# A change to a kernel

A Trainium2 kernel in raw Bass. Each change is traced through the code before it is run; then its result is given, and at the end why.

## The inputs

From the reference program:

~~~python
D_MODEL = 1024
BATCH = 1
SEQ = 2048
DEPTH = 1
DEC_BATCH = 8
DEC_SEQ = 4
PAST_LEN = 16384
PAGE_SIZE = 128
N_META = 16
D_MIX = D_MODEL
D_POOL = D_MIX // 2
D_REC = D_MIX - D_POOL
POOL_WINDOWS = (2, 4, 8, 16)
N_POOL_GROUPS = len(POOL_WINDOWS)
POOL_GROUP = D_POOL // N_POOL_GROUPS
POOL_BUF = max(POOL_WINDOWS) - 1
REC_HEAD_F = 128
N_REC_HEADS = D_REC // REC_HEAD_F
REC_HEAD_I = D_REC // N_REC_HEADS
REC_CHUNK = 64
D_FF = 2816
CONV_W = 3
D_IN = D_POOL + 4 * D_REC
EPS = 1e-6
kernel_name = 'hymba_pool_hgrn2_convffn_step'
_drawn_inputs = setup_inputs
def setup_inputs(seed: int = 0) -> dict:
    key = jax.random.key(seed)
    ks = jax.random.split(key, 21)
    nrm = lambda k, shape, s: jax.random.normal(k, shape, jnp.float32) * s
    return {
        'x_prompt': nrm(ks[0], (BATCH, SEQ, D_MODEL), 1.0),
        'x_sample': nrm(ks[1], (DEC_BATCH, DEC_SEQ, D_MODEL), 1.0),
        'state_pool': nrm(ks[2], (DEPTH, DEC_BATCH, POOL_BUF, D_POOL), 1.0),
        'state_rec': nrm(ks[3], (DEPTH, DEC_BATCH, N_REC_HEADS, REC_HEAD_F, REC_HEAD_I), 0.3),
        'state_conv': nrm(ks[4], (DEPTH, DEC_BATCH, CONV_W - 1, D_FF), 1.0),
        'meta_tokens': nrm(ks[5], (N_META, D_MODEL), 1.0),
        'norm1_g': 1.0 + nrm(ks[6], (DEPTH, D_MODEL), 0.02),
        'w_in': nrm(ks[7], (DEPTH, D_MODEL, D_IN), D_MODEL ** -0.5),
        'w_pool': nrm(ks[8], (DEPTH, N_POOL_GROUPS, POOL_GROUP, POOL_GROUP), POOL_GROUP ** -0.5),
        'pool_scale': 1.0 + nrm(ks[9], (DEPTH, D_POOL), 0.02),
        'lb_raw': nrm(ks[10], (DEPTH, D_REC), 0.1),
        'rec_norm_g': 1.0 + nrm(ks[11], (DEPTH, REC_HEAD_I), 0.02),
        'w_out': nrm(ks[12], (DEPTH, D_MIX, D_MODEL), D_MIX ** -0.5),
        'norm2_g': 1.0 + nrm(ks[13], (DEPTH, D_MODEL), 0.02),
        'w_a': nrm(ks[14], (DEPTH, D_MODEL, D_FF), D_MODEL ** -0.5),
        'w_b': nrm(ks[15], (DEPTH, D_MODEL, D_FF), D_MODEL ** -0.5),
        'conv_w': nrm(ks[16], (DEPTH, CONV_W, D_FF), CONV_W ** -0.5),
        'conv_b': nrm(ks[17], (DEPTH, D_FF), 0.01),
        'w_down': nrm(ks[18], (DEPTH, D_FF, D_MODEL), D_FF ** -0.5),
        'final_g': 1.0 + nrm(ks[19], (D_MODEL,), 0.02),
    }
def setup_inputs(seed=0):
    import zlib
    import numpy as np
    out = dict(_drawn_inputs(seed))
    spreads = {}
    factors = {'meta_tokens': 4.452,
     'pool_scale': 5.268,
     'rec_norm_g': 6.982,
     'norm2_g': 2.751,
     'conv_b': 8.0,
     'final_g': 2.843}
    for name, (base, spread) in spreads.items():
        noise = np.random.default_rng([zlib.crc32(name.encode()), seed]).standard_normal(out[name].shape)
        drawn = base * np.exp(spread * noise) if base else spread * noise
        out[name] = __import__('jax').numpy.asarray(drawn.astype(out[name].dtype))
    for name, factor in factors.items():
        out[name] = (out[name] * factor).astype(out[name].dtype)
    return out
~~~

## The kernel

This version passes the check below. Parts that the changes do not touch are left out, as marked.

~~~python
from contextlib import ExitStack, contextmanager
import numpy as np
import concourse.bass as bass
from concourse import mybir
F32 = mybir.dt.float32
F32R = mybir.dt.float32r
ALU = mybir.AluOpType
ACT = mybir.ActivationFunctionType
P = 128
D_MODEL = 1024
SEQ = 2048
DEC_BATCH = 8
# ... lines 13 to 22 left out
HEAD = N_META + SAMPLES
SEQS = 1 + DEC_BATCH
BLOCK = 512
BLOCKS = SEQ // BLOCK
TILES = BLOCK // P
WIDE = HEAD + BLOCK
CUT = HEAD + BLOCK // 2
FRONT, BACK = slice(0, CUT), slice(CUT, WIDE)
# ... lines 31 to 33 left out
UNITS = 96
U_F, U_Q, U_V, U_U, U_GATE, U_OUT, U_UP, U_DOWN = 0, 4, 8, 12, 16, 20, 28, 72
# ... lines 36 to 41 left out
FIRST_HALF_BANKS = (5, 6, 7, 4, 0)
# ... lines 43 to 54 left out
C_HMASK = C_RESET + WIDE
# ... lines 56 to 59 left out
def shape_tables():
# ... lines 61 to 68 left out
    reset = np.ones(WIDE, np.float32)
# ... lines 70 to 72 left out
    t[:, C_RESET:C_RESET + WIDE] = reset
# ... lines 74 to 85 left out
class Order:
    def __init__(self, engine, sem):
        self.engine, self.sem, self.base, self.n = engine, sem, 0, 0
    def mark(self, instruction):
        instruction.then_inc(self.sem, 1)
        self.n += 1
# ... lines 92 to 101 left out
def trunk_step(nc, x_prompt, x_sample, state_pool, state_rec, state_conv, meta_tokens, vectors, w_in, w_pool,
               w_out, w_a, w_b, w_down, final_g, tables,
               y_prompt, y_sample, pool_prompt, rec_prompt, conv_prompt, pool_sample, rec_sample, conv_sample):
    with ExitStack() as ctx:
        def sb(name, shape, dt=F32):
            return ctx.enter_context(nc.sbuf_tensor(name, shape, dt))
        def sem(name):
            return ctx.enter_context(nc.semaphore(name))
        h_hi = sb("h_hi", [P, KD, WIDE], F32R)
        h_lo = sb("h_lo", [P, KD, WIDE], F32R)
        x_tok = sb("x_tok", [P, TILES + 1, D_MODEL])
        with nc.sbuf_tensor("w_raw", [P, 4, 2, UNIT], F32) as w_raw:
            pass
        w_both = sb("w_both", [P, 4, 2, UNIT], F32R)
        w_lo = w_both[:, :, 0, :]
        w_hi = w_both[:, :, 1, :]
        w_split = nc.dram_tensor("w_split", [UNITS, P, 2 * UNIT], F32, kind="Internal").ap()
        with nc.sbuf_tensor("pooled", [P, HEADS, WIDE], F32) as pooled:
            pass
        act_hi = sb("act_hi", [P, 2, WIDE], F32R)
        act_lo = sb("act_lo", [P, 2, WIDE], F32R)
        tab = sb("tab", [P, C_END])
        vec = sb("vec", [P, V_END])
        wp = sb("wp", [P, HEADS, P])
        state = sb("state", [P, HEADS, P])
        conv_hist = sb("conv_hist", [P, FT, 2])
        u_hist = sb("u_hist", [P, HEADS, POOL_BUF])
        norms = sb("norms", [P, 4, TILES + 1])
        sumsq, var, rstd, rtmp = (norms[:, i, :] for i in range(4))
        osumsq = sb("osumsq", [P, TILES + 1, HEADS])
        ovar = sb("ovar", [P, (TILES + 1) * HEADS])
        orstd = sb("orstd", [P, (TILES + 1) * HEADS])
        ortmp = sb("ortmp", [P, (TILES + 1) * HEADS])
# ... lines 135 to 140 stand in the diff
        ident = tab[:, C_IDENT:C_IDENT + P]
        masks = tab[:, C_MASK:C_MASK + (1 + LEVELS) * P]
        reset = tab[:, C_RESET:C_RESET + WIDE]
        hmasks = tab[0:HEAD, C_HMASK:C_HMASK + (1 + HEAD_LEVELS) * HEAD]
        gain = [vec[:, V_N1:V_N1 + KD], vec[:, V_N2:V_N2 + KD]]
        def part(at, *shape):
# ... lines 147 to 161 left out
        q_t = part(0, HEADS, WIDE)
        k_t = part(2240, HEADS, WIDE)
        g_t = part(4480, HEADS, WIDE)
# ... lines 165 to 167 left out
        f_u = part(11840, 2, WIDE)
        f_low = part(12960, 2, WIDE)
        f_r = part(14080, 2, WIDE)
        f_one = part(19008, 2, WIDE)
        f_lb = part(20128, 2, WIDE)
# ... lines 173 to 197 left out
        acts = part(0, FT, WIDE)
# ... lines 199 to 209 left out
        w_hi_ready, w_ready, unit_done = sem("w_hi_ready"), sem("w_ready"), sem("unit_done")
# ... lines 211 to 218 left out
        hx_loaded, fg_loaded = sem("hx_loaded"), sem("fg_loaded")
        dve_order, act_order = sem("dve_order"), sem("act_order")
        setup_t, vec_ready, lb_exp, setup_done = sem("setup_t"), sem("vec_ready"), sem("lb_exp"), sem("setup_done")
        squared, hsquared, var_ready, guess_ready = sem("squared"), sem("hsquared"), sem("var_ready"), sem("guess_ready")
        xn_ready, hxn_ready, xt_done, hxt_done = sem("xn_ready"), sem("hxn_ready"), sem("xt_done"), sem("hxt_done")
# ... lines 224 to 230 stand in the diff
            sem("pooled_ready"), sem("pool_done"), sem("pool_hi"), sem("pool_taken"))
        pool_in_t, pool_in_taken, u_rows_t, u_rows_ready = (
            sem("pool_in_t"), sem("pool_in_taken"), sem("u_rows_t"), sem("u_rows_ready"))
        dec_ready, dec_exp, kd_ready, eg_ready, qe_ready, lv_ready = (
            sem("dec_ready"), sem("dec_exp"), sem("kd_ready"), sem("eg_ready"), sem("qe_ready"), sem("lv_ready"))
# ... lines 236 to 266 left out
        def win(w):
            return slice(w * P, (w + 1) * P)
        def main(t):
            return slice(HEAD + P * t, HEAD + P * (t + 1))
        def f_bank(head, hd):
            return 4 + head
        def two_banks(head):
            return f_bank(head, 1), head
# ... lines 275 to 278 left out
        def up_main(early, r, ab):
            front, back = up_banks(early, r, ab)
            if early:
                return [(ps[:, front, HEAD:CUT], slice(0, BLOCK // 2)), (ps[:, back, HEAD:CUT], slice(BLOCK // 2, BLOCK))]
            return [(ps[:, front:front + 2, HEAD:CUT], slice(0, BLOCK))]
# ... lines 284 to 301 left out
        def exponent(engine, b, h, i):
            g = g_t[:, h, HEAD:WIDE]
# ... lines 304 to 315 left out
        def _(sp):
# ... lines 317 to 321 left out
            def unit(b, slot, u, fours, dst, src, kept=None):
                if not (isinstance(b, int) and isinstance(u, int) and u < 4):
                    sp.wait_ge(unit_done, b * UNITS + u - 3)
                    if isinstance(b, int):
                        sp.wait_ge(split_stored[slot], 16 * fours)
                    elif isinstance(u, int) and u < 4:
                        sp.wait_ge(split_stored[slot], 16 * (UNITS // 4))
# ... lines 329 to 344 left out
            def body(b):
                for s in range(4):
                    unit(b, s, U_F + s, U_F // 4, raw(s, KD), w_in_t[:, :, 1024 + s * P:1024 + (s + 1) * P])
# ... lines 348 to 372 left out
                for n in range(2):
                    cols = slice(n * 512, (n + 1) * 512)
                    for j in range(2):
                        for s in range(4):
                            unit(b, s, U_DOWN + 12 * n + 4 * j + s, U_DOWN // 4 + 3 * n + j, raw(s, 2),
                                 wdown[:, 8 * j + 2 * s:8 * j + 2 * s + 2, cols])
# ... lines 379 to 389 left out
                    for s in range(4):
                        k = (16, 18, 20, 20)[s]
                        unit(b, s, U_DOWN + 12 * n + 8 + s, U_DOWN // 4 + 3 * n + 2, raw(s, 2), wdown[:, k:k + 2, cols])
# ... lines 393 to 411 left out
            for s in range(2, 4):
                keep(s, UNITS - 4 + s)
# ... lines 414 to 427 left out
        def _(pool):
# ... lines 429 to 445 left out
            for j in range(U_OUT // 4, UNITS // 4):
# ... lines 447 to 450 left out
        def _(pe):
# ... lines 452 to 455 left out
            def weights(b, u, s, fours):
                if isinstance(b, int):
                    pe.wait_ge(w_ready, u + 1)
                else:
                    pe.wait_ge(w_loaded[s], 16 * (UNITS // 4 * b + fours + 1))
            def wslot(s, k):
                return [w[:, s, :].rearrange("p (k n) -> p k n", k=k) for w in (w_hi, w_lo)]
            def features(s, out, cols):
                w = wslot(s, KD)
                for k in range(KD):
                    last = three(out, (w[0][:, k, :], w[1][:, k, :]), (h_hi[:, k, cols], h_lo[:, k, cols]),
# ... lines 467 to 506 left out
            def feature_tile(b, u, banks):
# ... lines 508 to 512 left out
                last.then_inc(unit_done, 1)
# ... lines 514 to 516 left out
            def token_tiles(b, u0, banks, hbank, hd, units=range(4)):
                for i in units:
                    weights(b, u0 + i, (u0 + i) % 4, (u0 + i) // 4)
                    w = wslot((u0 + i) % 4, 2)
                    for kk in range(2):
                        for t in range(TILES + hd):
                            cols = main(t) if t < TILES else slice(0, HEAD)
                            out = ps[:, banks[t], :] if t < TILES else ps[0:HEAD, hbank, :]
                            last = token_product(out, cols, 2 * i + kk, kk, w)
                    last.then_inc(unit_done, 1)
# ... lines 527 to 530 left out
            def out_by_token(b):
# ... lines 532 to 535 left out
                for i in range(2):
# ... lines 537 to 544 left out
                    last.then_inc(unit_done, 1)
                y_transposes(b, 0)
                pe.wait_ge(s_ready, 16 * b + 16)
                for i in range(2):
# ... lines 549 to 553 left out
                    last.then_inc(unit_done, 1)
# ... lines 555 to 562 left out
                for s in range(4):
                    for t in range(2, TILES):
                        last = product(s // 2, t, 2 + s % 2, s)
                    last.then_inc(unit_done, 1)
# ... lines 567 to 576 left out
            def first_out():
# ... lines 578 to 585 left out
                for i in range(2, 4):
                    for kk in range(2):
                        last = token_product(ps[0:HEAD, bank(0, TILES), :], slice(0, HEAD), 2 * i + kk, kk, wslot(i, 2))
                    last.then_inc(unit_done, 1)
            def first_out_and_norm():
                def product(t, i):
                    out, cols = (ps[:, FIRST_HALF_BANKS[t], :], main(t)) if t < TILES else (
                        ps[0:HEAD, FIRST_HALF_BANKS[t], :], slice(0, HEAD))
                    for kk in range(2):
                        last = token_product(out, cols, 2 * i + kk, kk, wslot(i, 2))
# ... lines 596 to 605 left out
                for i in range(4):
                    for t in range(2, TILES):
                        last = product(t, i)
                    last.then_inc(unit_done, 1)
# ... lines 610 to 618 left out
            def attention(b, hd):
                def scores(i):
                    h, w, n = i // TILES, i % TILES, 16 * b + i
                    if i == 0:
                        pe.wait_ge(g_ready, 4 * b + HEADS)
# ... lines 624 to 699 left out
            def pool_product(b, hd, g):
                pe.wait_ge(pooled_ready, 4 * b + g + 1)
                if hd:
                    pe.wait_ge(*((pool_taken, g) if g else (gate_taken, 4)))
                    nc.tensor.matmul(ps[:, 6, 0:CUT], wp[:, g, :], pooled[:, g, FRONT], start=True, stop=True)
                    nc.tensor.matmul(ps[:, 7, HEAD:CUT], wp[:, g, :], pooled[:, g, BACK], start=True,
# ... lines 706 to 711 left out
                nc.tensor.matmul(ps[:, 6 + g % 2, :], wp[:, g, :], pooled[:, g, HEAD:WIDE], start=True,
# ... lines 713 to 757 left out
                    pe.wait_ge(hof_ready, h + 1)
                    nc.tensor.transpose(ps[0:HEAD, 4, 0:P], o_feat, ident).then_inc(ho_done, 1)
            def body(b, hd):
                if not hd:
                    pe.wait_ge(h_ready, 2 * (8 * b + TILES))
# ... lines 763 to 768 stand in the diff
                        pe.wait_ge(x2_ready, 8 * b)
                    feature_tile(b, i, i % 4 if i >= 4 else f_bank(i, 0))
# ... lines 771 to 776 stand in the diff
                    pe.wait_ge(small_loaded, 16)
                    pe.wait_ge(pool_state_loaded, 16)
                    for g in range(HEADS):
                        last = nc.tensor.transpose(ps[:, 3, g * 120:(g + 1) * 120],
                                                   pool_rows[0:120, g * P:(g + 1) * P], ident[0:120, 0:120])
                    last.then_inc(pool_in_t, 1)
# ... lines 783 to 818 left out
            def up(b, hd):
                def first_pair():
                    n = 8 * b + 4
                    pe.wait_ge(h_ready, 2 * (n + 2))
                    for m in range(4):
                        r, ab = m // 2, m % 2
                        weights(b, U_UP + m, m, U_UP // 4)
                        features(m, ps[:, 2 * ab + r, 0:BLOCK // 2], slice(HEAD, HEAD + BLOCK // 2))
# ... lines 827 to 829 left out
                    for m in range(4):
                        features(m, ps[:, 2 * (m % 2) + m // 2, BLOCK // 2:BLOCK], slice(HEAD + BLOCK // 2, WIDE)).then_inc(
                            unit_done, 1)
                def pair(j):
                    for r in range(2):
# ... lines 835 to 838 left out
                        features(2 * r, ps[:, r, :], MAIN).then_inc(unit_done, 1)
                        weights(b, u + 1, 2 * r + 1, U_UP // 4 + j)
                        pe.wait_ge(act_ready, n - 1)
                        features(2 * r + 1, ps[:, 2 + r, :], MAIN).then_inc(unit_done, 1)
                def head_first():
# ... lines 844 to 848 left out
                    for m in range(4):
                        pe.wait_ge(w_ready, U_UP + m + 1)
                        high_features(m, ps[:, fronts[m], 0:CUT], FRONT)
# ... lines 852 to 855 left out
                    for m in range(4):
                        low_features(m, ps[:, fronts[m], 0:CUT], FRONT)
# ... lines 858 to 864 left out
                    for m in range(4):
                        if m == 3:
                            pe.wait_ge(hist_ready, 1)
                        high_features(m, ps[:, backs[m], HEAD:CUT], BACK)
                        pe.wait_ge(h_ready, 2 * (4 + TILES))
                        low_features(m, ps[:, backs[m], HEAD:CUT], BACK).then_inc(unit_done, 1)
                def head_pair(j):
                    for r in range(2):
# ... lines 873 to 876 left out
                        features_wide(2 * r, *up_banks(False, r, 0)).then_inc(unit_done, 1)
# ... lines 878 to 880 left out
                        features_wide(2 * r + 1, *up_banks(False, r, 1)).then_inc(unit_done, 1)
# ... lines 882 to 899 left out
            def down(b, hd):
                for n in range(2):
                    def ktile(i, kk, slot, wk, first, fin):
                        d = 2 * FT * b + FT * n + 2 * i + kk
                        pe.wait_ge(act_lo_ready, d + 1)
                        for t in range(TILES + hd):
                            if n and hd and first and t == 3:
                                pe.wait_ge(x2_ready, 8 * b + 2)
                            cols = main(t) if t < TILES else slice(0, HEAD)
                            out = ps[:, down_bank(n, t, hd), :] if t < TILES else ps[0:HEAD, down_bank(n, t, hd), :]
                            last = three(out, (act_hi[:, kk, cols], act_lo[:, kk, cols]),
                                         [w[:, slot, wk * 512:(wk + 1) * 512] for w in (w_hi, w_lo)], first, fin)
                        return last
                    def pair(i, slot, first):
                        weights(b, U_DOWN + 12 * n + i, slot, U_DOWN // 4 + 3 * n + i // 4)
                        ktile(i, 0, slot, 0, first, False).then_inc(act0_used, 1)
                        ktile(i, 1, slot, 1, False, False).then_inc(unit_done, 1)
# ... lines 917 to 937 left out
                    for kk in range(2):
                        weights(b, U_DOWN + 12 * n + 10 + kk, 2 + kk, U_DOWN // 4 + 3 * n + 2)
                        ktile(10, kk, 2 + kk, kk, False, kk == 1).then_inc(unit_done, 1)
            def first_gates():
# ... lines 942 to 948 left out
                for h in range(HEADS):
                    weights(0, U_F + h, h, U_F // 4)
                    high_features(h, ps[:, two_banks(h)[0], 0:CUT], FRONT)
# ... lines 952 to 955 left out
                for h in range(HEADS):
                    low_features(h, ps[:, two_banks(h)[0], 0:CUT], FRONT)
                pe.wait_ge(h_hi_ready, 2 * TILES)
                pe.wait_ge(t32_ready, 2 * TILES)
                for h in range(HEADS):
                    high_features(h, ps[:, two_banks(h)[1], HEAD:CUT], BACK)
                    pe.wait_ge(h_ready, 2 * TILES)
                    low_features(h, ps[:, two_banks(h)[1], HEAD:CUT], BACK).then_inc(unit_done, 1)
# ... lines 964 to 978 left out
        def _(act):
# ... lines 980 to 988 left out
            def root_guess(v, out, ready, value, signal):
                act.wait_ge(ready, value)
                own.mark(nc.scalar.activation(out, v, ACT.Ln))
                own.settle()
                nc.scalar.activation(out, out, ACT.Exp, scale=-0.5).then_inc(signal, 1)
# ... lines 994 to 1003 left out
            def decays(b, h, steps):
                for i in steps:
                    act.wait_ge(dec_ready, 8 * (4 * b + h) + i + 1)
                    nc.scalar.activation(dec[:, i % 2, :], dec[:, i % 2, :], ACT.Exp).then_inc(dec_exp, 1)
                    if i == LEVELS:
                        g = g_t[:, h, HEAD:WIDE]
# ... lines 1010 to 1045 left out
                                         accum_out=osumsq[0:HEAD, TILES, h:h + 1]).then_inc(ho_squared, 1)
                    if h + 1 < HEADS:
                        take_u(h + 1)
                head_states_out(HEADS - 1)
            def body(b, hd):
                lo = 0 if hd else HEAD
                one = tab[:, C_RESET + 1:C_RESET + 2]
                for h in range(HEADS):
                    u, r, l1, l2 = (t[:, h % 2, lo:WIDE] for t in (f_u, f_r, f_one, f_lb))
                    act.wait_ge(f_taken, 4 * b + h + 1)
# ... lines 1056 to 1061 stand in the diff
                    own.settle()
                    nc.scalar.activation(r, l1, ACT.Exp, scale=-1.0).then_inc(f_exp, 1)
                for h in range(HEADS):
                    act.wait_ge(unit_done, UNITS * b + U_Q + h + 1)
                    if hd:
                        front, back = two_banks(h)
                        nc.scalar.activation(q_t[:, h, FRONT], ps[:, front, 0:CUT], ACT.Silu)
                        nc.scalar.activation(q_t[:, h, BACK], ps[:, back, HEAD:CUT], ACT.Silu).then_inc(q_taken, 1)
                    else:
                        nc.scalar.activation(q_t[:, h, HEAD:WIDE], ps[:, h, :], ACT.Silu).then_inc(q_taken, 1)
# ... lines 1072 to 1077 left out
                act.wait_ge(unit_done, UNITS * b + U_V + 4)
# ... lines 1079 to 1084 left out
                def take_gate(g):
                    act.wait_ge(unit_done, UNITS * b + U_GATE + g + 1)
                    act.wait_ge(eg_ready, 4 * b + g + 1)
                    if hd:
                        nc.scalar.copy(gate_t[:, g, FRONT], ps[:, 6, 0:CUT])
                        nc.scalar.copy(gate_t[:, g, BACK], ps[:, 7, HEAD:CUT]).then_inc(gate_taken, 1)
                    else:
                        nc.scalar.copy(gate_t[:, g, HEAD:WIDE], ps[:, 6 + g % 2, :]).then_inc(gate_taken, 1)
                def silu(g):
                    act.wait_ge(gate_taken, 4 * b + g + 1)
                    nc.scalar.activation(gate_t[:, g, lo:WIDE], gate_t[:, g, lo:WIDE], ACT.Silu).then_inc(gate_ready, 1)
                def take_u(g):
                    act.wait_ge(unit_done, UNITS * b + U_U + g + 1)
                    if g:
                        act.wait_ge(pooled_ready, 4 * b + g)
                    if hd:
# ... lines 1101 to 1105 left out
                        nc.scalar.copy(u_ext(hd)[:, POOL_BUF:POOL_BUF + BLOCK].rearrange("p (a n) -> p a n", a=2),
                                       ps[:, 6:8, HEAD:CUT]).then_inc(u_taken, 1)
                    else:
                        nc.scalar.copy(u_ext(hd)[:, POOL_BUF:POOL_BUF + BLOCK], ps[:, u_bank(g), :]).then_inc(u_taken, 1)
                def pool_high(g):
                    act.wait_ge(pool_done, 4 * b + g + 1)
                    sc = vec[:, V_SCALE + g:V_SCALE + g + 1]
                    if hd:
                        nc.scalar.activation(h_hi[:, g, FRONT], ps[:, 6, 0:CUT], ACT.Copy, scale=sc)
                        nc.scalar.activation(h_hi[:, g, BACK], ps[:, 7, HEAD:CUT], ACT.Copy, scale=sc).then_inc(pool_hi, 1)
                    else:
                        nc.scalar.activation(h_hi[:, g, HEAD:WIDE], ps[:, 6 + g % 2, :], ACT.Copy,
                                             scale=sc).then_inc(pool_hi, 1)
# ... lines 1119 to 1203 left out
                def up_take(j, r, early, ready, value):
                    ft = 2 * j + r
                    bias = vec[:, bass.ds(V_CONV_B + ft, 1)]
# ... lines 1207 to 1210 left out
                    if hd:
                        head_take(j, r, early, bias, w2)
                        return
                    nc.scalar.copy(a_ext[:, r, 2:2 + BLOCK], ps[:, r, :])
                    nc.scalar.activation(conv[:, r, :], ps[:, r, :], ACT.Identity, bias=bias, scale=w2).then_inc(
                        a_taken, 1)
                def head_take(j, r, early, bias, w2):
                    m = 2 * j + r
                    front = up_banks(early, r, 0)[0]
# ... lines 1220 to 1224 left out
                    own.mark(nc.scalar.copy(hae[:, 0, 2:2 + N_META], ps[:, front, 0:N_META]))
                    own.mark(nc.scalar.copy(hae[:, 1:SEQS, 2:2 + DEC_SEQ],
                                            ps[:, front, N_META:HEAD].rearrange("p (n t) -> p n t", t=DEC_SEQ)))
                    for piece, cols in up_main(early, r, 0):
                        nc.scalar.copy(like(a_ext[:, r, 2 + cols.start:2 + cols.stop], piece), piece)
                    own.settle()
                    nc.scalar.activation(hcv, hae[:, :, 2:2 + N_META], ACT.Identity, bias=bias, scale=w2).then_inc(
                        ha_taken, 1)
                    for piece, cols in up_main(early, r, 0):
                        last = nc.scalar.activation(like(conv[:, r, cols], piece), piece, ACT.Identity, bias=bias, scale=w2)
# ... lines 1235 to 1241 left out
                def up_tile(j, r, first):
                    up_take(j, r, first, unit_done, UNITS * b + U_UP + 4 * j + 2 * r + 1)
# ... lines 1244 to 1265 left out
                def split(n, i, kk, first):
                    u = UNITS * b + U_DOWN + 12 * n
                    if not first:
                        if kk == 0:
                            act.wait_ge(act0_used, 20 * b + 10 * n + i)
                        else:
                            act.wait_ge(unit_done, u + i)
                    elif n:
                        act.wait_ge(unit_done, u - 1 + kk)
# ... lines 1275 to 1279 left out
                    nc.scalar.copy(act_hi[:, kk, lo:WIDE],
                                   acts[:, bass.ds(2 * i + kk, 1), lo:WIDE].rearrange("p a b -> p (a b)")).then_inc(
# ... lines 1282 to 1328 left out
            def scaled(t):
                nc.scalar.activation(xn[:, t % 2, :], x_tok[:, t, :], ACT.Copy, scale=rstd[:, t:t + 1]).then_inc(xn_ready, 1)
# ... lines 1331 to 1339 left out
            nc.scalar.activation(lb[:, 0, :], lb[:, 0, :], ACT.Exp).then_inc(lb_exp, 1)
# ... lines 1341 to 1344 left out
            nc.scalar.activation(xn[0:HEAD, 0, :], x_tok[0:HEAD, TILES, :], ACT.Copy,
                                 scale=rstd[0:HEAD, TILES:TILES + 1]).then_inc(hxn_ready, 1)
# ... lines 1347 to 1378 left out
        def _(dve):
            own = Order(dve, dve_order)
            v = nc.vector
            def root(x, y, t, mean, ready, guess, gvalue, src, told=False):
                own.settle()
                v.tensor_scalar(x, src, mean, EPS, ALU.mult, ALU.add).then_inc(ready, 1)
                root_step(x, y, t, guess, gvalue, told)
            def root_step(x, y, t, guess, gvalue, told=False):
                dve.wait_ge(guess, gvalue)
                own.mark(v.tensor_tensor(t, y, y, ALU.mult))
                own.settle()
                own.mark(v.tensor_tensor(t, t, x, ALU.mult))
                own.settle()
                own.mark(v.tensor_scalar(t, t, -0.5, 1.5, ALU.mult, ALU.add))
# ... lines 1393 to 1395 left out
                else:
                    own.mark(v.tensor_tensor(y, y, t, ALU.mult))
# ... lines 1398 to 1446 left out
            def gate_bounds():
                dve.wait_ge(lb_exp, 1)
                own.mark(v.reciprocal(lb[:, 1, :], lb[:, 0, :]))
                own.settle()
                own.mark(v.tensor_tensor(lb[:, 3, :], lb[:, 0, :], lb[:, 1, :], ALU.mult))
                own.settle()
# ... lines 1453 to 1459 stand in the diff
                two = slice(2, TILES)
                dve.wait_ge(squared, 2)
                dve.wait_ge(hsquared, 1)
                root(var[:, :], rstd[:, :], rtmp[:, :], 1.0 / D_MODEL, first_var_ready, first_guess_ready, 1, sumsq[:, :],
                     True)
# ... lines 1465 to 1477 left out
            def residual_and_norm(b, hd):
                n = 8 * b + 4
                banks = FIRST_TOKEN_BANKS if hd else TOKEN_BANKS
                c = slice(512, 1024)
                if hd:
                    half_residual(0, 1, 0, U_OUT + 4, x1_ready, hx1_ready)
                    dve.wait_ge(hx1_product, 1)
                    v.tensor_tensor(x_tok[0:HEAD, TILES, c], x_tok[0:HEAD, TILES, c], ps[0:HEAD, FIRST_HALF_BANKS[TILES], :],
                                    ALU.add).then_inc(hx1_ready, 1)
                    one = slice(TILES, TILES + 1)
# ... lines 1488 to 1494 left out
                def add(t):
                    if hd:
                        v.tensor_tensor(x_tok[:, t, c], x_tok[:, t, c], ps[:, FIRST_HALF_BANKS[t], :], ALU.add).then_inc(
                            x1_ready, 1)
                    else:
                        x = x_tok[:, t, :].rearrange("p (n c) -> p n c", n=2)
                        v.tensor_tensor(x, x, ps[:, 2 * t:2 * t + 2, :], ALU.add).then_inc(x1_ready, 2)
                for t in range(2):
                    dve.wait_ge(x1_product, 2 * b + t + 1)
                    add(t)
                    one = slice(t, t + 1)
# ... lines 1506 to 1518 left out
                dve.wait_ge(unit_done, UNITS * b + U_OUT + 8)
                for t in range(2, TILES):
                    add(t)
                two = slice(2, TILES)
# ... lines 1523 to 1537 left out
                    rows(n, 1, x_tok, t, banks[t], False)
            def forget_gates(b, hd):
                lo = 0 if hd else HEAD
                c = slice(lo, WIDE)
                def clamp(h):
                    dve.wait_ge(unit_done, UNITS * b + U_F + h + 1)
# ... lines 1544 to 1551 stand in the diff
                    low = f_low[:, h % 2, c]
                    own.mark(v.scalar_tensor_tensor(out=low, in0=low, scalar=lb[:, 2, h:h + 1], in1=f_one[:, h % 2, c],
                                                    op0=ALU.mult, op1=ALU.subtract))
                    own.settle()
                    own.mark(v.tensor_tensor(low, low, f_lb[:, h % 2, c], ALU.add))
                    own.settle()
                    v.tensor_tensor_scan(g_t[:, h, c], reset[:, c], low, 0.0, ALU.mult, ALU.add).then_inc(g_ready, 1)
                def keys(h):
                    dve.wait_ge(f_exp, 4 * b + h + 1)
                    u, r, step = f_u[:, h % 2, c], f_r[:, h % 2, c], f_one[:, h % 2, c]
                    own.mark(v.scalar_tensor_tensor(out=step, in0=u, scalar=1.0, in1=r, op0=ALU.add, op1=ALU.mult))
                    own.settle()
                    own.mark(v.scalar_tensor_tensor(out=r, in0=step, scalar=-2.0, in1=r, op0=ALU.add, op1=ALU.mult))
                    own.settle()
                    own.mark(v.scalar_tensor_tensor(out=k_t[:, h, c], in0=u, scalar=f_rest[:, h:h + 1], in1=r,
# ... lines 1567 to 1569 left out
                for h in range(HEADS):
                    cumulate(h)
                    keys(h)
                    if h + 2 < HEADS:
                        own.settle()
                        dve.wait_ge(g_ready, 4 * b + h + 1)
                        clamp(h + 2)
                own.settle()
            def window_sums(src, bufs, size, g, dims):
                now, shift = src, 1
                for i in range(g + 1):
# ... lines 1581 to 1584 left out
                    own.mark(v.tensor_tensor(dims(nxt, start, size), dims(now, start, size),
                                             dims(now, start - shift, size - shift), ALU.add))
# ... lines 1587 to 1589 left out
            def pool_low(b, hd, g):
                dve.wait_ge(pool_hi, 4 * b + g + 1)
                sc = vec[:, V_SCALE + g:V_SCALE + g + 1]
                for p, cols in ((ps[:, 6, 0:CUT], FRONT), (ps[:, 7, HEAD:CUT], BACK)) if hd else (
                        (ps[:, 6 + g % 2, :], slice(HEAD, WIDE)),):
                    last = v.scalar_tensor_tensor(out=h_lo[:, g, cols], in0=p, scalar=sc,
                                                  in1=h_hi[:, g, cols].bitcast(F32), op0=ALU.mult, op1=ALU.subtract)
                last.then_inc(pool_taken, 1)
            def pool_group(b, hd, g, between=None):
                w = WINDOWS[g]
                if hd:
# ... lines 1601 to 1604 left out
                    own.mark(v.tensor_copy(
# ... lines 1606 to 1609 left out
                if hd:
                    own.mark(v.tensor_copy(u_hist[:, g, :], hu_ext[:, 0, EXT - POOL_BUF:EXT]))
# ... lines 1612 to 1617 left out
                    own.mark(v.tensor_tensor(s[:, 0, POOL_BUF:EXT], s[:, 0, POOL_BUF:EXT],
# ... lines 1619 to 1629 left out
                own.mark(v.tensor_copy(ue[:, 0:POOL_BUF], u_hist[:, g, :]))
                own.settle()
                own.mark(v.tensor_copy(u_hist[:, g, :], ue[:, BLOCK:BLOCK + POOL_BUF]))
                s = window_sums(ue, (u_sum[:, 0, :], u_sum[:, 1, :]), POOL_BUF + BLOCK, g, lambda t, a, z: t[:, a:z])
                v.scalar_tensor_tensor(out=pooled[:, g, HEAD:WIDE], in0=s[:, POOL_BUF:POOL_BUF + BLOCK],
                                       scalar=1.0 / w, in1=ue[:, POOL_BUF:POOL_BUF + BLOCK], op0=ALU.mult,
                                       op1=ALU.subtract).then_inc(pooled_ready, 1)
            def pool_states():
                dve.wait_ge(pool_in_t, 1)
                dve.wait_ge(g_ready, 4)
                own.mark(v.memset(hu_ext, 0.0))
                own.mark(v.memset(hu_sum[:, :, :], 0.0))
                own.settle()
                v.tensor_copy(pool_in, ps[:, 3, 0:480]).then_inc(pool_in_taken, 1)
            def head_clear():
                own.mark(v.memset(h_lv[:, :, :], 0.0))
                for d in h_dec:
                    own.mark(v.memset(d[:, :, :], 0.0))
# ... lines 1648 to 1679 left out
            def head_attention():
                dve.wait_ge(v_taken, 4)
                for h in range(HEADS):
# ... lines 1683 to 1692 left out
                    own.mark(v.tensor_tensor(ha_all[0:HEAD, :], ps[0:HEAD, 0, 0:(1 + HEAD_LEVELS) * HEAD], hmasks,
                                             ALU.mult))
                    own.settle()
                    v.tensor_reduce(ha_t[0:HEAD, :], ha_all[0:HEAD, :].rearrange("p (l t) -> p t l", t=HEAD),
                                    mybir.AxisListType.X, ALU.add).then_inc(hat_ready, 1)
# ... lines 1698 to 1705 left out
            def states_updated(h):
                dve.wait_ge(hs_done, h + 1)
                v.tensor_copy(state[:, h, :], ps[:, 1, 0:P])
                for n in range(DEC_BATCH):
                    c = N_META + n * DEC_SEQ + DEC_SEQ - 1
                    i = n + 1
                    last = v.scalar_tensor_tensor(out=s0[h % 2][:, n, :], in0=s0[h % 2][:, n, :],
                                                  scalar=h_dec[h % 2][:, 1, c:c + 1],
                                                  in1=ps[:, 1 + i // 4, (i % 4) * P:(i % 4 + 1) * P], op0=ALU.mult,
                                                  op1=ALU.add)
# ... lines 1716 to 1723 left out
            def operand(b, h, i):
                q, k = q_t[:, h, HEAD:WIDE], k_t[:, h, HEAD:WIDE]
# ... lines 1726 to 1743 left out
            def attention(b, hd):
                def masked(i):
# ... lines 1746 to 1752 left out
                    if hd:
                        if n:
                            dve.wait_ge(o_done, n)
                        v.tensor_tensor(a_sum, a_all[:, 0:4 * P], a_all[:, 4 * P:8 * P], ALU.add).then_inc(at_ready, 1)
                        return
                    own.mark(v.tensor_tensor(a_all[:, 0:4 * P], a_all[:, 0:4 * P], a_all[:, 4 * P:8 * P], ALU.add))
                    own.settle()
                    dve.wait_ge(o_done, n - 1 if i else n)
                    v.tensor_tensor(a_two[:, i % 2, :], a_all[:, 0:2 * P], a_all[:, 2 * P:4 * P], ALU.add).then_inc(
                        at_ready, 1)
                masked(0)
                for i in range(HEADS * TILES):
# ... lines 1765 to 1770 left out
                    v.scalar_tensor_tensor(out=state[:, h, :], in0=state[:, h, :], scalar=g_end[:, h, w:w + 1],
                                           in1=ps[:, 5, P:2 * P], op0=ALU.mult, op1=ALU.add).then_inc(s_ready, 1)
# ... lines 1773 to 1780 left out
            def mixer_output(b, hd):
# ... lines 1782 to 1787 left out
                for t in (list(range(TILES)) if not hd else [TILES] + list(range(TILES))):
                    rows = slice(0, P) if t < TILES else slice(0, HEAD)
# ... lines 1790 to 1815 left out
            def half_residual(b, hd, n, unit, ready, hready):
                c = slice(n * 512, (n + 1) * 512)
# ... lines 1818 to 1820 left out
                dve.wait_ge(unit_done, UNITS * b + unit)
                def to(t):
                    return bank(n, t) if ready is x1_ready else down_bank(n, t, hd)
                for t in range(TILES):
                    v.tensor_tensor(x_tok[:, t, c], x_tok[:, t, c], ps[:, to(t), :], ALU.add).then_inc(ready, 1)
                    if hd and t == 0:
                        v.tensor_tensor(x_tok[0:HEAD, TILES, c], x_tok[0:HEAD, TILES, c],
                                        ps[0:HEAD, to(TILES), :], ALU.add).then_inc(hready, 1)
            def up(b, hd):
                if hd:
                    own.mark(v.memset(ha_ext[:, :, :], 0.0))
                    dve.wait_ge(conv_in_t, 1)
                    own.mark(v.tensor_copy(conv_in[:, :, :], ps[:, 7, 0:FT * 16].rearrange("p (f n) -> p f n", f=FT)))
                    own.settle()
                def tile(j, r, first, last=False):
# ... lines 1836 to 1839 left out
                    if hd:
# ... lines 1841 to 1847 left out
                        own.mark(v.tensor_copy(conv_hist[:, bass.ds(ft, 1), :], hae[:, 0:1, N_META:N_META + 2]))
                        v.tensor_copy(conv_out[:, bass.ds(ft, 1), :].rearrange("p a (n r) -> p (a n) r", r=2),
                                      hae[:, 1:SEQS, DEC_SEQ:DEC_SEQ + 2])
                        own.mark(v.scalar_tensor_tensor(out=hcv, in0=hae[:, :, 1:1 + N_META], scalar=w1, in1=hcv,
                                                        op0=ALU.mult, op1=ALU.add))
                        own.settle()
                        v.scalar_tensor_tensor(out=hcv, in0=hae[:, :, 0:N_META], scalar=w0, in1=hcv,
                                               op0=ALU.mult, op1=ALU.add).then_inc(hconv_ready, 1)
                    ae, cv = a_ext[:, r, :], conv[:, r, :]
                    own.mark(v.tensor_copy(ae[:, 0:2], conv_hist[:, bass.ds(ft, 1), :].rearrange("p a b -> p (a b)")))
                    own.settle()
                    dve.wait_ge(a_taken, n + 1)
                    own.mark(v.scalar_tensor_tensor(out=cv, in0=ae[:, 1:1 + BLOCK], scalar=w1, in1=cv, op0=ALU.mult,
                                                    op1=ALU.add))
                    own.settle()
                    v.scalar_tensor_tensor(out=cv, in0=ae[:, 0:BLOCK], scalar=w0, in1=cv, op0=ALU.mult,
                                           op1=ALU.add).then_inc(conv_ready, 1)
# ... lines 1865 to 1868 left out
                    dve.wait_ge(unit_done, UNITS * b + U_UP + 4 * j + 2 * r + 2)
                    if hd:
                        front = up_banks(first, r, 1)[0]
                        dve.wait_ge(hgelu_ready, n + 1)
                        v.tensor_tensor(acts[:, bass.ds(ft, 1), 0:N_META], hcv[:, 0:1, :],
                                        ps[:, front:front + 1, 0:N_META], ALU.mult)
                        v.tensor_tensor(
                            acts[:, bass.ds(ft, 1), N_META:HEAD].rearrange("p a (n t) -> p (a n) t", t=DEC_SEQ),
                            hcv[:, 1:SEQS, 0:DEC_SEQ],
                            ps[:, front, N_META:HEAD].rearrange("p (n t) -> p n t", t=DEC_SEQ),
                            ALU.mult).then_inc(hb_taken, 1)
                    dve.wait_ge(gelu_ready, n + 1)
                    for piece, cols in up_main(first, r, 1) if hd else [(ps[:, 2 + r, :], slice(0, BLOCK))]:
                        end = v.tensor_tensor(
                            like(acts[:, bass.ds(ft, 1), HEAD + cols.start:HEAD + cols.stop].rearrange("p a b -> p (a b)"),
                                 piece), like(gelu[:, r, cols], piece), piece, ALU.mult)
# ... lines 1885 to 1892 left out
            def down_low(b, hd, n, i):
                lo = 0 if hd else HEAD
                for kk in range(2):
                    dve.wait_ge(act_hi_ready, 2 * FT * b + FT * n + 2 * i + kk + 1)
                    v.tensor_tensor(act_lo[:, kk, lo:WIDE],
                                    acts[:, bass.ds(2 * i + kk, 1), lo:WIDE].rearrange("p a b -> p (a b)"),
                                    act_hi[:, kk, lo:WIDE].bitcast(F32), ALU.subtract).then_inc(act_lo_ready, 1)
            def down(b, hd):
# ... lines 1901 to 1907 left out
                v.tensor_scalar(var[:, :], sumsq[:, :], 1.0 / D_MODEL, EPS, ALU.mult, ALU.add).then_inc(var_ready, 1)
# ... lines 1909 to 1936 left out
            def body(b, hd):
                forget_gates(b, hd)
                dve.wait_ge(g_ready, 4 * b + HEADS)
# ... lines 1940 to 1946 left out
                    head_attention()
                    dve.wait_ge(pooled_ready, HEADS)
                attention(b, hd)
                mixer_output(b, hd)
                residual_and_norm(b, hd)
# ... lines 1952 to 1957 stand in the diff
            dve.wait_ge(setup_t, 1)
            own.mark(v.tensor_copy(vec[:, :], ps[:, 7, 0:V_END]))
            own.settle()
            raw = vec[:, V_LB:V_LB + HEADS]
            own.mark(v.tensor_copy(lb[:, 3, :], raw))
            own.settle()
            v.tensor_tensor(lb[:, 0, :], raw, lb[:, 3, :], ALU.subtract).then_inc(vec_ready, 1)
# ... lines 1965 to 1995 left out
~~~

## The check

Each version is built for the chip and then run in the instruction-level simulator with its race detector on. The run must end, and the outputs must be finite and agree with the reference within bounds. A version can fail by a data race, a semaphore race, a deadlock, NaN or inf, wrong values, a read of memory that it has not written, or a refusal by the build. The simulator fills memory that was never written with NaN and refuses most reads of bytes that still belong to an earlier tile.

## Change 1, to the kernel above

~~~diff
--- before.py
+++ after.py
@@ -135,6 +135,7 @@
         lb = sb("lb", [P, 4, HEADS])
         f_rest = lb[:, 3, :]
         o_junk = sb("o_junk", [P, P])
+        below = sb("below", [P, 1])[:, :]
         g_end = sb("g_end", [P, HEADS, TILES])
         arena = sb("arena", [P, 24956])
         ps = ctx.enter_context(nc.psum_tensor("ps", [P, 8, 512], F32))
@@ -224,7 +225,7 @@
         t32_ready, ht32_ready, h_hi_ready, hh_hi_ready = (
             sem("t32_ready"), sem("ht32_ready"), sem("h_hi_ready"), sem("hh_hi_ready"))
         h_ready, hh_ready = sem("h_ready"), sem("hh_ready")
-        f_taken, f_exp, f_ln, g_ready = sem("f_taken"), sem("f_exp"), sem("f_ln"), sem("g_ready")
+        f_taken, f_low_taken, f_exp, f_ln, g_ready = sem("f_taken"), sem("f_low_taken"), sem("f_exp"), sem("f_ln"), sem("g_ready")
         q_taken, u_taken, v_taken = sem("q_taken"), sem("u_taken"), sem("v_taken")
         gate_taken, gate_ready, yg_ready, hyg_ready = sem("gate_taken"), sem("gate_ready"), sem("yg_ready"), sem("hyg_ready")
         pooled_ready, pool_done, pool_hi, pool_taken = (
@@ -763,6 +764,7 @@
                 for i in range(4 if hd else 0, 8):
                     if hd:
                         pe.wait_ge(f_taken, i - 3)
+                        pe.wait_ge(f_low_taken, i - 3)
                         feature_tile(b, i, two_banks(i - 4))
                         continue
                     if i == 1:
@@ -771,6 +773,7 @@
                 if hd:
                     pe.wait_ge(q_taken, 3)
                 pe.wait_ge(f_taken, 4 * b + 4)
+                pe.wait_ge(f_low_taken, 4 * b + 4)
                 token_tiles(b, U_V, [v_bank(t, hd) for t in range(TILES)], v_bank(TILES, 1), hd)
                 pe.wait_ge(q_taken, 4 * b + 4)
                 if hd:
@@ -1056,6 +1059,11 @@
                     if h >= 2:
                         act.wait_ge(g_ready, 4 * b + h - 1)
                     own.mark(nc.scalar.activation(u, u, ACT.Exp, scale=-1.0))
+                    front, back = two_banks(h)
+                    for z, cols in ((ps[:, front, 0:CUT], FRONT), (ps[:, back, HEAD:CUT], BACK)) if hd else (
+                            (ps[:, f_bank(h, hd), :], slice(HEAD, WIDE)),):
+                        last = nc.scalar.activation(f_low[:, h % 2, cols], z, ACT.Relu, scale=-1.0, bias=below)
+                    last.then_inc(f_low_taken, 1)
                     own.settle()
                     own.mark(nc.scalar.activation(l1, u, ACT.Ln, bias=one))
                     nc.scalar.activation(l2, u, ACT.Ln, scale=lb[:, 0, h:h + 1], bias=one).then_inc(f_ln, 1)
@@ -1453,7 +1461,7 @@
                 own.mark(v.tensor_tensor(lb[:, 0, :], lb[:, 3, :], lb[:, 3, :], ALU.subtract))
                 own.settle()
                 own.mark(v.tensor_scalar(lb[:, 1, :], lb[:, 0, :], -1.0, 1.0, ALU.mult, ALU.add))
-                own.mark(v.tensor_scalar(lb[:, 2, :], lb[:, 0, :], 0.0, None, ALU.is_le))
+                own.mark(v.tensor_scalar(lb[:, 2, :], lb[:, 0, :], 0.0, -1.0, ALU.is_le, ALU.mult))
                 own.settle()
                 v.tensor_scalar(f_rest, lb[:, 1, :], -1.0, None, ALU.mult).then_inc(setup_done, 1)
             def first_norm():
@@ -1544,8 +1552,7 @@
                     front, back = two_banks(h)
                     for z, cols in ((ps[:, front, 0:CUT], FRONT), (ps[:, back, HEAD:CUT], BACK)) if hd else (
                             (ps[:, f_bank(h, hd), :], slice(HEAD, WIDE)),):
-                        v.tensor_scalar(f_u[:, h % 2, cols], z, -40.0, None, ALU.max)
-                        last = v.tensor_scalar(f_low[:, h % 2, cols], z, 40.0, 0.0, ALU.add, ALU.min)
+                        last = v.tensor_scalar(f_u[:, h % 2, cols], z, -40.0, None, ALU.max)
                     last.then_inc(f_taken, 1)
                 def cumulate(h):
                     dve.wait_ge(f_ln, 4 * b + h + 1)
@@ -1952,6 +1959,7 @@
                 up(b, hd)
                 down(b, hd)
                 final_norm(b, hd)
+            v.memset(below, -40.0)
             v.memset(sumsq[:, :], 1.0).then_inc(sums_cleared, 1)
             v.memset(osumsq[:, :, :], 1.0).then_inc(sums_cleared, 1)
             dve.wait_ge(sums_cleared, 2)
~~~

### Trace

1. The hunks in order.
- New SBUF tensor `below`, [P, 1] fp32.
- New semaphore `f_low_taken`.
- PE, `hd` branch of the q loop: adds `pe.wait_ge(f_low_taken, i - 3)` before `feature_tile(b, i, two_banks(i - 4))`.
- PE: adds `pe.wait_ge(f_low_taken, 4 * b + 4)` before the v `token_tiles`.
- ACT, gate loop: a new `ACT.Relu` reads the f banks of PSUM, writes `f_low[:, h % 2, cols]`, takes `bias=below`, increments `f_low_taken`.
- DVE `gate_bounds`: `lb[:, 2, :]` becomes the `is_le` result times -1.
- DVE `clamp`: the `f_low` write is removed; `f_taken` moves to the last `f_u` write.
- DVE setup: `v.memset(below, -40.0)`, with no `then_inc` and no `own.mark`.

2. Values. The old term was `min(z + 40, 0) * m` with m the 0/1 mask. The new activation computes `func(scale * in + bias)`, so `relu(-z - 40)`, which equals `-min(z + 40, 0)`. The scalar is now `-m`, and the product is `min(z + 40, 0) * m` again. For z = -50, m = 1: old -10; new 10 times -1 = -10. For z = 3 both give zero. `cumulate` is the printed reader of `lb[:, 2, h:h + 1]`. The arithmetic is unchanged.

3. Operands. ScalarE reads PSUM and writes SBUF in fp32; a [128, 1] pointer bias is an allowed form. The Trainium skill, "ScalarE: Activation LUTs", states that relu is filler in every table set, so no set lacks it between `Exp` and `Ln`. Shapes match: `ps[:, front, 0:CUT]` against `FRONT`, `ps[:, back, HEAD:CUT]` (256 columns) against `BACK` (WIDE - CUT = 256). `below` itself holds 4 bytes per partition; the full sum cannot be formed from the printed lines.

4. PSUM banks, ACT against DVE and PE. `two_banks(h)` gives `(4 + h, h)`; later blocks use bank `4 + h`. Does the Relu read a bank while `clamp(h)` still reads it? ACT begins head h with `act.wait_ge(f_taken, 4 * b + h + 1)`. `f_taken` is attached to the last `tensor_scalar` of `clamp(h)`, and that clamp follows `dve.wait_ge(unit_done, UNITS * b + U_F + h + 1)`. So for b = 0, h = 0 the value 1 covers banks 4 and 0, and for b = 3, h = 3 the value 16 covers bank 7. The matmul writes and the DVE reads of that bank precede the Relu. DVE meanwhile reads banks of other heads: `clamp(h + 2)` touches `6 + h` and `h + 2`, never `4 + h` or `h`.

5. PSUM reuse by PE. First block: i = 4..7 waits `f_low_taken >= 1..4` before overwriting `two_banks(0..3)`. Each head increments once, after its last Relu, so the counts match head for head. Later blocks: q units go to banks `i % 4` = 0..3, which the Relu does not read there; the v tiles follow `f_low_taken >= 4 * b + 4` (8, 12, 16). The final count is 4 blocks times 4 = 16. The next block's f matmuls come after that same wait in PE order, and the wait `pe.wait_ge(f_low_taken, 4 * b + 4)` closes the reuse.

6. Deadlock. The Relu of head h needs `f_taken >= 4b + h + 1` and, for h >= 2, `g_ready >= 4b + h - 1`. `clamp(2)` follows `cumulate(0)`, which needs `f_ln >= 4b + 1` from ACT head 0. `clamp(3)` follows `cumulate(1)`. These depend only on the f units, which PE finishes before the new waits. ACT's q loop comes after its gate loop, so PE's wait for `f_low_taken = 4` is met by work that needs no q unit. The chain has no cycle.

7. `f_low` between ACT and DVE. Write then read: `cumulate(h)` waits `f_ln >= 4b + h + 1`, incremented by the `l2` activation, issued after the Relu on ScalarE's strict FIFO queue, and after the Relu's own increment on `f_low_taken`. The increment DVE consumes comes from the producing engine later in its queue, so this is an ACT-to-DVE semaphore edge downstream of the write. Overwrite after read: for h = 2, 3 `act.wait_ge(g_ready, 4 * b + h - 1)` covers the scan of head h - 2, which reads slot `h % 2`. For h = 0, 1 in block b > 0, ACT has passed `f_taken >= 4b + h + 1`, raised by a clamp that follows `dve.wait_ge(g_ready, 4 * b + HEADS)` of the previous block. `f_low` is `part(12960, 2, WIDE)` of the arena, and the Relu writes it after the clamp that used to write it, so earlier tenants of those bytes stay covered by that edge. The write is done before `cumulate(h)`, so later tenants are covered as before.

8. `below`: who writes it before the first read? Only `v.memset(below, -40.0)`, which carries no increment. Is it ordered before the Relu? The next lines are two memsets with `.then_inc(sums_cleared, 1)` and `dve.wait_ge(sums_cleared, 2)`. DVE therefore stalls until two instructions queued behind the memset have completed. The Trainium skill, "PSUM — Partial Sum Buffer", gives VectorE's queue as strict FIFO and says increments attached to an engine instruction fire on its completion. After that wait come `vec_ready`, `setup_done` and `f_taken`, and ACT reads `below` only after `act.wait_ge(f_taken, 4 * b + h + 1)`. The chain is memset, later DVE completions, DVE wait, clamp, `f_taken`, Relu. The edge is transitive rather than direct, but each link is a printed line.

9. Neighbours on ACT. The preceding `Exp` writes `u` and is marked; the Relu touches neither `u` nor `l1`. `own.settle()` still stands between `Exp` and the `Ln` that reads `u`. The two Relus of the first block write disjoint columns. On DVE, the removed instruction took no wait with it, and `f_taken` still counts one per head. In `gate_bounds` the altered line keeps its `own.mark` and the `settle` after it.

10. Semaphore waits on `f_low_taken`: one incrementing engine, one increment per head, monotone thresholds, no clear. Each wait value is reached by one particular increment. The number of semaphores declared in the left-out lines cannot be counted; one is added.

11. Weighing. Values are equal, counts agree, the bank reuse is guarded, and no cycle appears. The riskiest new accesses are the Relu's read of `below` and DVE's read of `f_low`, both ordered through increments on later instructions of the writing engine. The first is closed by `dve.wait_ge(sums_cleared, 2)` followed by `act.wait_ge(f_taken, 4 * b + h + 1)`, the second by `dve.wait_ge(f_ln, 4 * b + h + 1)`. If either edge were judged insufficient the failure would be a data race. The forecast is a pass.

Verdict before the run: it passes the check (chance of passing: 82 in 100).

### Result

The version passed the check.

## Why change 1 passed

A near version failed with a data race:

~~~text
PsumBankConflict: PSUM bank conflict (core 0): Activation READ(ps) and the earlier DVE READ(ps) both use PSUM bank 4, partitions 0-31, and nothing orders them: the earlier instruction is DVE instruction #41 and engine Activation is only synchronized with DVE instructions through #40.
Prior Instruction I-9101 : DVE TensorScalarPtr wait:S[unit_done]>=1 out=[dt.float32@arena_set+11840:[[24956, 128], [1, 304]]] in=[dt.float32@ps_set+2048:[[4096, 128], [1, 304]], -40] op0=AluOpType.max reverse0=False op1=AluOpType.bypass reverse1=False apply_transpose=False is_tensor_scalar_addr=False is_scalar_tensor_tensor=False is_tensor_tensor_scan=False negate_second_output=False 
[cut]
~~~

From that version to this one:

~~~diff
--- before.py
+++ after.py
@@ -1056,7 +1056,8 @@
                 for h in range(HEADS):
                     u, r, l1, l2 = (t[:, h % 2, lo:WIDE] for t in (f_u, f_r, f_one, f_lb))
-                    act.wait_ge(unit_done, UNITS * b + U_F + h + 1)
+                    act.wait_ge(f_taken, 4 * b + h + 1)
                     if h >= 2:
                         act.wait_ge(g_ready, 4 * b + h - 1)
+                    own.mark(nc.scalar.activation(u, u, ACT.Exp, scale=-1.0))
                     front, back = two_banks(h)
                     for z, cols in ((ps[:, front, 0:CUT], FRONT), (ps[:, back, HEAD:CUT], BACK)) if hd else (
@@ -1064,6 +1065,4 @@
                         last = nc.scalar.activation(f_low[:, h % 2, cols], z, ACT.Relu, scale=-1.0, bias=below)
                     last.then_inc(f_low_taken, 1)
-                    act.wait_ge(f_taken, 4 * b + h + 1)
-                    own.mark(nc.scalar.activation(u, u, ACT.Exp, scale=-1.0))
                     own.settle()
                     own.mark(nc.scalar.activation(l1, u, ACT.Ln, bias=one))
~~~

The new `ACT.Relu` makes ScalarE a second reader of the f banks that DVE's `clamp(h)` also reads. The Trainium skill, "PSUM — Partial Sum Buffer", states that two engines on one bank and quadrant at once collide, reads against reads included; the message enforces the same rule.

The line that holds it is `act.wait_ge(f_taken, 4 * b + h + 1)`, standing before the Relu. `f_taken` is attached to the last `tensor_scalar` of `clamp(h)`, which itself follows the `unit_done` wait, so the matmuls and DVE's reads of that head's banks finish first. The clamp that DVE may run meanwhile belongs to another head and uses other banks.

The near version put the Relu behind `act.wait_ge(unit_done, UNITS * b + U_F + h + 1)` and waited for `f_taken` only afterwards. Both engines were then released by the same value of `unit_done`. The message names I-9101: `wait:S[unit_done]>=1`, `max` with -40, 304 columns from `ps_set+2048`. That is bank 4 (4 × 512), the `FRONT` read of `clamp(0)` in block 0. The Activation side is cut from the message; it is likely the Relu of `ps[:, front, 0:CUT]` for head 0. Neither version was run on the chip, and the simulator pass settles nothing there.

The trace in hindsight. Step 4 decided it: it asked whether the Relu reads a bank while `clamp(h)` does and closed on the `f_taken` wait. Step 11 ranked `below` and `f_low` as riskiest and omitted this access, where the near version broke. Step 4 named the wrong neighbour: `clamp(h + 2)` follows `dve.wait_ge(f_ln, 4 * b + h + 1)`, so it cannot run beside the Relu of head h; `clamp(h + 1)` may, on banks `5 + h` and `h + 1`, and the conclusion stands.

Step 8's "After that wait come `vec_ready`, `setup_done` and `f_taken`" holds, but the calls placing `setup_done` and `f_taken` there are in left-out lines, so its "each link is a printed line" is false. Step 5's "final count" of 16 assumes four blocks run, which `BLOCKS` = 2048 // 512 supports. Step 7's arena tenants rested on left-out layout.

The result settles, for the checker, that the queue-ordered edges on `below` and `f_low` are accepted, and that space and semaphores suffice.

To carry over. When a PSUM read moves to a second engine while the first still reads that bank, check that a semaphore orders the two readers; a shared wait on the producing matmul does not, since read against read on one bank and quadrant collides.
